# A change to a kernel

A Trainium2 kernel in raw Bass. Each change is traced through the code before it is run; then its result is given, and at the end why.

## The inputs

From the reference program:

~~~python
D_MODEL = 1024
BATCH = 1
SEQ = 512
DEPTH = 1
N_Q_HEADS = 16
N_KV_HEADS = 2
HEAD_DIM = 64
Q_PER_KV = N_Q_HEADS // N_KV_HEADS
WINDOW = 128
BLOCK = 128
ROPE_THETA = 500000.0
ROPE_DIM = HEAD_DIM // 4
ATTN_W = N_Q_HEADS * HEAD_DIM
KV_W = N_KV_HEADS * HEAD_DIM
CONV_CH = D_MODEL
CONV_WIDTH = 31
D_FF = 2816
PLE_DIM = 256
EPS = 1e-6
NEG_INF = -1e30
SPLIT_SIZES = (ATTN_W, KV_W, KV_W, 2 * CONV_CH, 2 * D_MODEL)
D_IN = sum(SPLIT_SIZES)
CHUNK = 64
MIX_WIDTH = D_MODEL
POOL_WIDTH = MIX_WIDTH // 2
POOL_WINDOWS = (2, 4, 8, 16)
POOL_GROUPS = len(POOL_WINDOWS)
POOL_GROUP_DIM = POOL_WIDTH // POOL_GROUPS
DN_WIDTH = MIX_WIDTH - POOL_WIDTH
DN_HEADS = 4
DN_HEAD_DIM = DN_WIDTH // DN_HEADS
CONV_K = 4
IN_COLS = POOL_WIDTH + 4 * DN_WIDTH + 2 * DN_HEADS
MEM_LEN = 256
XA_HEADS = 4
XA_HEAD_DIM = D_MODEL // XA_HEADS
D_FF_2 = 4 * D_MODEL
_drawn_inputs = setup_inputs
def setup_inputs(seed=0):
    out = dict(first_inputs(seed))
    for name, value in second_inputs(seed + 1).items():
        if name != "x":
            out[name + "_2"] = value
    return out
def setup_inputs(seed=0):
    import zlib
    import numpy as np
    out = dict(_drawn_inputs(seed))
    spreads = {}
    factors = {'q_norm': 8.0,
     'k_norm': 8.0,
     'sinks': 8.0,
     'dw_b': 4.417,
     'conv_ln_g': 2.899,
     'conv_ln_b': 8.0,
     'ffn2_norm': 2.922,
     'ple_gate_norm': 5.893,
     'a_log_2': 3.201,
     'dt_bias_2': 8.0,
     'dn_out_norm_g_2': 4.824,
     'norm_xattn_g_2': 8.0,
     'mem_norm_g_2': 8.0,
     'norm_mlp_g_2': 7.014}
    for name, (base, spread) in spreads.items():
        noise = np.random.default_rng([zlib.crc32(name.encode()), seed]).standard_normal(out[name].shape)
        drawn = base * np.exp(spread * noise) if base else spread * noise
        out[name] = __import__('jax').numpy.asarray(drawn.astype(out[name].dtype))
    for name, factor in factors.items():
        out[name] = (out[name] * factor).astype(out[name].dtype)
    return out
~~~

## The kernel

This version passes the check below. Parts that the changes do not touch are left out, as marked.

~~~python
import numpy as np
T, D = 512, 1024
EPS = 1e-6
NHEAD, NKV = 16, 2
DFF, DFF2, MEM = 2816, 4096, 256
DNH = 4
NEG = -1e30
def gain_layout():
    out, at = {}, 0
    for name, n in (("ffn1_norm", 8), ("mix_norm", 8), ("q_norm", 1), ("k_norm", 1), ("sinks", 16),
                    ("dw_w", 248), ("dw_b", 8), ("conv_ln_g", 8), ("conv_ln_b", 8), ("ffn2_norm", 8),
                    ("ple_norm", 8), ("ple_gate_norm", 8), ("norm_mix_g_2", 8), ("pool_scale_2", 4),
# ... lines 13 to 68 left out
    def tick(self, kind, *names, by=1):
        kind = f"{self.tag}_{kind}"
        self.count[kind] = self.count.get(kind, 0) + by
        for name in names:
            assert name not in self.book.new, name
            self.book.new[name] = kind, self.count[kind]
        return self.sem(kind), by
    def wait_ge(self, *name):
        if self.book.known is None:
            return
        kind, value = self.book.known[name]
        if self.met.get(kind, 0) < value:
            self.met[kind] = value
            self.e.wait_ge(self.sem(kind), value)
def build(nc, io, book, plan):
# ... lines 84 to 88 left out
    MUL, ADD, SUB = ALU.mult, ALU.add, ALU.subtract
    GL, GN = gain_layout()
    ctx = ExitStack()
    with ctx:
# ... lines 93 to 109 left out
        RAWS, WS = 3, 3
        Hh, Hl = glob("Hh", [128, 8, T], F32R), glob("Hl", [128, 8, T], F32R)
        LOW = cursor[0]
        cursor[0] += 16384
        whi = [glob(f"whi{i}", [128, 1024], F32R) for i in range(WS)]
        wlo = [glob(f"wlo{i}", [128, 1024], F32R) for i in range(WS)]
        PB = cursor[0]
# ... lines 117 to 119 left out
        scr = [glob(f"scr{i}", [128, T]) for i in range(6)]
        acc = glob("acc", [128, T])
        Rt = glob("Rt", [128, T])
# ... lines 123 to 130 left out
        ident, ones, epsc = cg[:, 0:128], cg[:, 128:256], cg[:, 256:257]
# ... lines 132 to 134 left out
        A_hi = {t: [at(f"{t}Ah0", LOW, [128, 8, T], F32R), at(f"{t}Ah1", PB + 16384, [128, 8, T], F32R)] for t in ("f1", "f2", "f3")}
        A_lo = {t: [at(f"{t}Al0", PB, [128, 8, T], F32R), at(f"{t}Al1", PB + 32768, [128, 8, T], F32R)] for t in ("f1", "f2", "f3")}
# ... lines 137 to 192 left out
        def cols(name, n):
            if name not in small_at:
                small_at[name] = small_next[0]
                small_next[0] += n
                assert small_next[0] <= 512
            return small[:, small_at[name]:small_at[name] + n]
        def gcol(name, j=0, n=1):
            a = GL[name][0] + j
            return gains[:, a:a + n]
        out_r = io["out"].rearrange("(j p) t -> p j t", p=128)
        x_r = io["x"].rearrange("(j p) t -> p j t", p=128)
        make = lambda kind: ctx.enter_context(nc.semaphore(f"s_{kind}"))
        pieces, ends, held_by, bank_of, starts_at = [], {}, {}, {}, [0]
        ring = list(range(8))
        blocks = {"f1": (8, 8, 6), "f2": (8, 8, 6), "f3": (8, 8, 8, 8)}
# ... lines 208 to 217 left out
        def ps(key):
            return banks[bank_of[key]]
# ... lines 220 to 232 left out
        def tensor_program(pe):
            e = pe.e
            def take(key, pin=False):
                b = ring.pop(0)
                if not pin:
                    ring.append(b)
                bank_of[key] = b
                if b in held_by:
                    pe.wait_ge("free", held_by[b])
                held_by[b] = key
                return banks[b]
            def piece(name, row, nk, cols, width=128):
                i = len(pieces)
                pieces.append({"name": name, "row": row, "nk": nk, "cols": cols, "width": width, "n": nk * width, "at": starts_at[0]})
                starts_at[0] += 128 * nk * width
                h = whi[i % WS][:, :].rearrange("p (k c) -> p k c", c=width)
                lo = wlo[i % WS][:, :].rearrange("p (k c) -> p k c", c=width)
                return i, h, lo
            def gemm(key, name, row, nk, cols, xh, xl, xn, k0=0, n=T, part=None, pin=False):
# ... lines 252 to 255 left out
                while k < nk:
                    m = min(8, nk - k)
                    i, h, lo = piece(name, row + k, m, cols)
                    pe.wait_ge("whi", i)
                    for kk in range(m):
                        at_ = k0 + k + kk
                        pe.wait_ge("hi", xn, at_)
# ... lines 263 to 266 left out
                        pe.wait_ge("wlo", i)
                        done = part != "first" and k + kk == nk - 1
                        ins = e.matmul(out, lo[:, kk, :], a, start=False, stop=done)
                    ins.then_inc(*pe.tick("gemm", ("piece", i), *([("gemm", key)] if k + m == nk and part != "first" else [])))
# ... lines 271 to 274 left out
            def gemm_two(keys, name, cols, xh, xl, xn):
                made = []
                for key, c in zip(keys, cols):
                    take(key)
                    made.append((key, *piece(name, 0, 8, [(c, 128)])))
                    ends[key] = len(pieces)
                for tiles in (range(7), (7,)):
                    for key, i, h, lo in made:
                        out = ps(key)[:, :]
                        pe.wait_ge("whi", i)
                        for k in tiles:
                            pe.wait_ge("hi", xn, k)
# ... lines 287 to 289 left out
                            pe.wait_ge("wlo", i)
                            ins = e.matmul(out, lo[:, k, :], xh[:, k, :], start=False, stop=k == 7)
                        if k == 7:
                            ins.then_inc(*pe.tick("gemm", ("piece", i), ("gemm", key)))
            def columns(key, src, into, nb=4, at_=0):
                for b in range(nb):
                    ins = e.matmul(into[:, at_ + b:at_ + b + 1], src[:, 128 * b:128 * b + 128], ones[:, 0:1], start=True, stop=True)
                ins.then_inc(*pe.tick("sums", ("cols", key)))
            def spread(key, c, up, pin=False):
                b = take(("R", key), pin)
                pe.wait_ge(*up)
                for k in range(c.shape[1]):
                    ins = e.matmul(b[:, 128 * k:128 * k + 128], c[:, k:k + 1].to_broadcast([128, 128]), ident, start=True, stop=True)
                ins.then_inc(*pe.tick("spread", ("spread", key)))
            def norm_columns(name, nb=4):
                b = take(("cols", name))
                pe.wait_ge("ld", "cg")
                pe.wait_ge("sum", name, 7)
                columns(name, acc, b, nb)
            def norm_R(name, nb=4):
                spread(name, cols(("r", name), nb), ("r", name))
            def ffn(tag, hname, xh, xl, wup, wdown, glu, hooks):
                for what, b in ffn_order(tag):
                    for f in range(f0[tag][b], f0[tag][b] + blocks[tag][b]) if what == "up" else ():
                        if glu:
                            gemm((tag, "g", f), wup, 0, 8, [(128 * f, 128)], xh, xl, hname)
                            if hooks:
                                hooks.pop(0)()
# ... lines 318 to 324 stand in the diff
            ffn("f1", "f1", Hh, Hl, "ffn1_wgu", "ffn1_wdown", True, [nothing, lambda: norm_columns("f1"), lambda: norm_R("f1")])
            def gated(j, part):
                gemm(("ca" if part == 0 else "cb", j), "w_in", 0, 8, [(1280 + 1024 * part + 128 * j, 128)], Hh, Hl, "mix", pin=part == 0)
                if part:
                    ring.append(bank_of["ca", j])
            gated(0, 0)
            norm_columns("mix")
            gated(0, 1)
            norm_R("mix")
            for j in range(1, 4):
                gated(j, 0)
                gated(j, 1)
            gemm("v", "w_in", 0, 8, [(1152, 128)], Hh, Hl, "mix")
            ssq, ssk = take("ssq", pin=True), take("ssk", pin=True)
            pe.wait_ge("ld", "c1")
            def rope_stats(tile):
                s, g = scr[3 + tile % 2], scr[tile % 2]
                pe.wait_ge("rope_sq", tile)
                for b in range(4):
                    into = ssk[:, 2 * b:2 * b + 2] if tile == 0 else ssq[:, 16 * b + 2 * tile - 2:16 * b + 2 * tile]
                    ins = e.matmul(into, s[:, 128 * b:128 * b + 128], cg[:, 257:259], start=True, stop=True)
                ins.then_inc(*pe.tick("sums", ("rope_ss", tile)))
                b2 = take(("perm", tile))
                pe.wait_ge("rope_g", tile)
                e.matmul(b2[:, :], perm, g[:, :], start=True, stop=True).then_inc(*pe.tick("perm", ("perm", tile)))
            for tile in range(9):
                gemm(("rope", tile), "w_in", 0, 8, [(64 * (tile - 1), 64), (448 + 64 * tile, 64)] if tile else [(1024, 128)], Hh, Hl, "mix")
                if tile == 0:
                    bv = take("vt")
                    pe.wait_ge("v")
                    for b in range(4):
                        ins = e.transpose(bv[:, 128 * b:128 * b + 128], scr[2][:, 128 * b:128 * b + 128], ident)
# ... lines 357 to 359 left out
                if tile == 4:
                    b = take(("R", "k"))
# ... lines 362 to 365 left out
                    ins.then_inc(*pe.tick("spread", ("spread", "k")))
# ... lines 367 to 427 left out
            for j in range(8):
# ... lines 429 to 435 left out
                if j == 7:
                    b = take(("cols", "lnv"))
                    pe.wait_ge("sum", "lnv", 7)
# ... lines 439 to 453 left out
            def e_columns():
                b = take(("cols", "e"))
                pe.wait_ge("sum", "e", 7)
# ... lines 457 to 498 left out
            ins.then_inc(*pe.tick("sums", ("bt",)))
# ... lines 500 to 505 left out
            def chunk(h):
# ... lines 507 to 512 left out
                for blk in range(4):
                    sl, sq = slice(128 * blk, 128 * blk + 128), slice(4 + 128 * blk, 132 + 128 * blk)
# ... lines 515 to 517 left out
                for blk in range(4):
                    sl, sq = slice(128 * blk, 128 * blk + 128), slice(4 + 128 * blk, 132 + 128 * blk)
# ... lines 520 to 579 left out
            def pool_out(g):
                b = take(("po", g))
                pe.wait_ge("whi", i_p)
                pe.wait_ge("hi", "pool", g)
# ... lines 584 to 586 left out
                pe.wait_ge("wlo", i_p)
# ... lines 588 to 660 left out
            def v_x(half, between):
                two = [take(("xv", half, 0)), take(("xv", half, 1))]
                for m in range(4):
# ... lines 664 to 666 left out
                    for kk in range(2):
                        k = 2 * m + kk
                        for a in range(2):
                            mt = slice(128 * a, 128 * a + 128)
                            pe.wait_ge("whi", i)
                            e.matmul(two[a][:, :], mh[:, k, mt], h[:, kk, :], start=k == 0, stop=False)
                            e.matmul(two[a][:, :], ml[:, k, mt], h[:, kk, :], start=False, stop=False)
                            pe.wait_ge("wlo", i)
                            ins = e.matmul(two[a][:, :], mh[:, k, mt], lo[:, kk, :], start=False, stop=k == 7)
                    ins.then_inc(*pe.tick("gemm", ("piece", i), *([("gemm", ("xv", half))] if m == 3 else [])))
# ... lines 677 to 693 left out
            def pv_x(h):
                pe.wait_ge("vm", h // 2)
                pe.wait_ge("PX", h, 1)
                for kk in range(2):
                    b = take(("xo_", h, kk))
# ... lines 699 to 703 left out
            norm_columns("xq")
            q_x(2)
            q_x(3)
            norm_columns("mem", 2)
            k_x(0)
            k_x(1)
            norm_R("mem", 2)
# ... lines 711 to 720 left out
            k_x(5)
            q_x(6)
            scores_x(2)
            q_x(7)
            k_x(6)
            k_x(7)
            turn_x(2)
            v_x(1, {1: lambda: scores_x(3)})
            turn_x(3)
            pv_x(2)
            pv_x(3)
# ... lines 732 to 739 stand in the diff
            def load(key, dst, src):
                e.dma_start(dst, src).then_inc(*sp.tick(f"ld_{key}", ("ld", key), by=16))
            def weights(upto):
                for i in range(before.get("at", 0), min(upto, len(plan))):
                    c, r = plan[i], i % RAWS
                    if i >= RAWS:
                        sp.wait_ge("whi", i - RAWS)
                        if not is_early(i - RAWS):
                            sp.wait_ge("wlo", i - RAWS)
                    n = c["n"]
                    src = io["w"][c["at"]:c["at"] + 128 * n].rearrange("(p f) -> p f", p=128)
                    e.dma_start(raw[r][:, 0:n], src).then_inc(*sp.tick(f"raw{r}", ("raw", i), by=16))
                    if is_early(i):
                        sp.wait_ge("kept", i)
                        sp.wait_ge("piece", i - WS)
                        e.dma_start(wlo[i % WS][:, 0:n].bitcast(F32), early_at(i)).then_inc(*sp.tick(f"lo{i % WS}", ("wlo", i), by=16))
                    before["at"] = i + 1
            def keep(m):
                i = early_pieces()[m]
                sp.wait_ge("lo2", m)
                e.dma_start(early_at(i), lo2[m % 2][:, :].bitcast(F32)).then_inc(*sp.tick(f"kept{m % 2}", ("kept", i), by=16))
            def make_early():
                for m, i in enumerate(early_pieces()):
                    weights(m + 6)
                    if m >= 2:
                        sp.wait_ge("hi2", m - 2)
# ... lines 766 to 768 left out
                    e.dma_start(raw2[m % 2][:, :], src).then_inc(*sp.tick(f"raw2{m % 2}", ("raw2", m), by=16))
# ... lines 770 to 779 left out
            make_early()
            weights(ends[last_down("f1")] + 2)
            sp.wait_ge("gemm", last_down("f1"))
            sp.wait_ge("kept", early_pieces()[-1])
            load("mask", P8[:, 0, :], io["mask"])
            weights(ends["cp", 7] + 2)
            sp.wait_ge("lo", "mo", 7)
            load("p", pin[:, :, :], io["p"].rearrange("(j p) t -> p j t", p=128))
            weights(ends[last_down("f2")] + 2)
            load("c2", c2[:, :], io["c2"])
            weights(ends["w2", 7] + 2)
# ... lines 791 to 800 stand in the diff
            def weights(upto):
                for i in range(before.get("at", 0), min(upto, len(plan))):
                    n = plan[i]["n"]
                    act.wait_ge("raw", i)
                    if i >= WS:
                        act.wait_ge("piece", i - WS)
                    e.copy(whi[i % WS][:, 0:n], raw[i % RAWS][:, 0:n]).then_inc(*act.tick("whi", ("whi", i)))
                    before["at"] = i + 1
            def after(key):
                weights(ends[key] + 2)
            def make_early(n):
                for m in range(before.get("early", 0), min(before.get("early", 0) + n, len(early_pieces()))):
# ... lines 813 to 815 left out
                    e.copy(hi2[:, :], raw2[m % 2][:, :]).then_inc(*act.tick("hi2", ("hi2", m)))
                    before["early"] = m + 1
            def high(dst, src, xn, k, *more):
                e.copy(dst, src).then_inc(*act.tick("hi", ("hi", xn, k), *more))
            def squares(name, j, src, n=T):
                if j >= 3:
                    act.wait_ge("sum", name, j - 2)
                d = acc[:, 0:n] if j == 0 else scr[3 + j % 2][:, 0:n]
                e.activation(d, src, AF.Square).then_inc(*act.tick("sq", ("sq", name, j)))
            def norm_tile(name, gname, j, src, hi, n=T):
                e.activation(hi[:, j, 0:n], src, AF.Copy, scale=gcol(gname, j)).then_inc(*act.tick("hi", ("hi", name, j)))
                squares(name, j, src, n)
            def deviation(key, n, scale, *frees):
                act.wait_ge("cols", key)
                e.activation(cols(("sd", key), n), ps(("cols", frees[0] if frees else key))[:, 0:n], AF.Sqrt, bias=epsc, scale=scale).then_inc(
                    *act.tick("sd", ("sd", key), ("free", ("cols", frees[0] if frees else key))))
            def norm_R(name, prev, n=T):
                act.wait_ge("spread", name)
                if prev:
                    act.wait_ge("R_done", prev)
                e.copy(Rt[:, 0:n], ps(("R", name))[:, 0:n]).then_inc(*act.tick("R", ("R", name), ("free", ("R", name))))
            def glu(tag, f):
                b = next(i for i in range(len(f0[tag])) if f < f0[tag][i] + blocks[tag][i])
                s = scr[f % 3]
# ... lines 840 to 844 left out
                high(A_hi[tag][b % 2][:, f - f0[tag][b], :], s[:, :], (tag, b), f - f0[tag][b])
            def ffn(tag, name, prev, glu_, following):
                for what, b in ffn_order(tag):
                    for f in range(f0[tag][b], f0[tag][b] + blocks[tag][b]) if what == "up" else ():
                        after((tag, "u", f))
                        if f == 0:
                            deviation(name, 4, 1.0 / D)
                            weights(ends[tag, "u", f] + 3)
                            norm_R(name, prev)
                        if tag == "f1" and f:
                            make_early(2)
                        glu_(tag, f)
                    for j in range(8) if what == "down" else ():
# ... lines 858 to 864 stand in the diff
            for j in range(3):
                e.dma_start(x[:, j, :], x_r[:, j, :]).then_inc(*act.tick(f"ld_x{j}", ("ld", f"x{j}"), by=16))
            weights(1)
            act.wait_ge("ld", "first")
            for j in range(8):
                act.wait_ge("ld", f"x{j}")
                e.activation(Hh[:, j, :], x[:, j, :], AF.Copy, scale=gcol("ffn1_norm", j)).then_inc(*act.tick("hi", ("hi", "f1", j)))
            weights(2)
            for j in range(8):
                squares("f1", j, x[:, j, :])
                if j == 3:
# ... lines 876 to 884 left out
            def sigmoid_gate(j):
                act.wait_ge("cb_r", j)
                s = scr[j % 3] if j < 4 else scr[3 + j % 2]
                e.activation(s[:, :], s[:, :], AF.Sigmoid).then_inc(*act.tick("sig", ("cb_s", j)))
            after(("cb", 0))
            deviation("mix", 4, 1.0 / D)
            norm_R("mix", "f1")
# ... lines 892 to 898 left out
            e.copy(scr[2][:, :], ps("v")[:, :]).then_inc(*act.tick("v", ("v",), ("free", "v")))
            def rope(tile):
                s, g = scr[3 + tile % 2], scr[tile % 2]
                act.wait_ge("gemm", ("rope", tile))
                if tile >= 2:
                    act.wait_ge("rope_ss", tile - 2)
                e.activation(s[:, :], ps(("rope", tile))[:, :], AF.Square).then_inc(*act.tick("rope_sq", ("rope_sq", tile)))
                if tile >= 2:
                    act.wait_ge("rope", tile - 2)
                e.activation(g[:, :], ps(("rope", tile))[:, :], AF.Copy, scale=gcol("q_norm" if tile else "k_norm")).then_inc(
                    *act.tick("rope_g", ("rope_g", tile), ("free", ("rope", tile))))
            def head_deviation(key, n, at_):
                c = rq[:, at_:at_ + 4 * n]
                act.wait_ge("hd_ss", key)
                e.activation(c, c, AF.Sqrt, bias=epsc, scale=1.0 / 64).then_inc(*act.tick("sd", ("hd_sd", key)))
# ... lines 914 to 925 left out
            def soft(i):
# ... lines 927 to 934 left out
                for u in range(2):
                    for par in range(2):
                        h = 2 * u + par
                        b = ps(("sc", i, par))
                        ins = e.activation(P4[:, h, lo:256], b[:, 256 * u + lo:256 * u + 256], AF.Exp, bias=nm[:, h:h + 1],
                                           scale=fac[:, h:h + 1], accum_out=sm[:, h:h + 1])
# ... lines 941 to 949 left out
            def turn(i):
# ... lines 951 to 953 left out
                for kb in range(1 if n == 0 else 0, 2):
                    act.wait_ge("tr", i, kb)
                    e.copy(PT[:, kb, :, 2 * (i % 2):2 * (i % 2) + 2, :], ps(("tr", i, kb))[:, :].rearrange("p (h a c) -> p h a c", h=2, a=2)).then_inc(
                        *act.tick("pt", ("pt", i, kb), ("free", ("tr", i, kb))))
            def pv(i):
# ... lines 959 to 962 left out
                e.copy(aoh[:, j:j + 2, 128 * n:128 * n + 128], ps(("pv", i))[:, 0:256].rearrange("p (j c) -> p j c", j=2)).then_inc(*act.tick("hi", *names))
# ... lines 964 to 986 left out
            def ln_silu(j):
                act.wait_ge("ln", j)
                e.activation(upad[:, j, 32:544], upad[:, j, 32:544], AF.Silu, bias=gcol("conv_ln_b", j), scale=gcol("conv_ln_g", j)).then_inc(*act.tick("silu", ("c", j)))
# ... lines 990 to 997 left out
            for j in range(8):
                after(("ap", j))
                if j == 3:
                    act.wait_ge("cols", "ln")
                    e.activation(cols("mu", 4), ps(("cols", "ln"))[:, 0:4], AF.Copy, scale=1.0 / D).then_inc(*act.tick("sd", ("mu",), ("free", ("cols", "ln"))))
# ... lines 1003 to 1092 left out
                e.activation(cols(("sd", key), 16), ps(("cols", key))[:, 0:16], AF.Sqrt, bias=epsc, scale=1.0).then_inc(
                    *act.tick("sd", ("sd", key), ("free", ("cols", key))))
# ... lines 1095 to 1164 left out
            def turn_T(lv):
                for h in range(4):
# ... lines 1167 to 1169 left out
                    e.copy(flat(Tm, h), ps(("tt", lv, h))[:, :]).then_inc(*act.tick("Tm", ("Tm", lv, h), ("free", ("tt", lv, h))))
            def level(lv):
                for h in range(4):
# ... lines 1173 to 1175 left out
                    e.copy(flat(Xm, h), ps(("ix", lv, h))[:, :]).then_inc(*act.tick("Xm", ("Xm", lv, h), ("free", ("ix", lv, h))))
# ... lines 1177 to 1204 left out
            def pool_out(g):
                act.wait_ge("gemm", ("po", g))
                act.wait_ge("pl", 3)
                e.activation(scr[po[g]][:, :], ps(("po", g))[:, :], AF.Copy, scale=gcol("pool_scale_2", g)).then_inc(
# ... lines 1209 to 1215 left out
            for h in range(4):
                act.wait_ge("u", h)
                e.copy(flat(u_, h), ps(("u", h))[:, :]).then_inc(*act.tick("u", ("u_", h), ("free", ("u", h))))
# ... lines 1219 to 1224 left out
            def on_square(c):
# ... lines 1226 to 1228 left out
                e.activation(scr[c % 2][:, :], ps(("o", c))[:, :], AF.Square).then_inc(*act.tick("sq", ("on_sq", c)))
            def on_high(c):
                deviation(("on", c), 4, 1.0 / 128)
            def yd_high(c):
                act.wait_ge("on", c)
                names = [("hi", "yd", h) for h in range(4)] if c == 3 else []
                e.copy(Ydh[:, :, 128 * c:128 * c + 128], scr[4 + c % 2][:, :].rearrange("p (h c) -> p h c", h=4)).then_inc(*act.tick("hi", ("ydh", c), *names))
# ... lines 1236 to 1254 left out
            def q_x(j):
# ... lines 1256 to 1258 left out
                e.copy(qx[:, j, :], ps(("xq", j))[:, :]).then_inc(*act.tick("qx", ("qx", j), ("free", ("xq", j))))
            def soft_x(h):
# ... lines 1261 to 1264 left out
                for n in range(4):
                    ins = e.activation(P[h % 2][:, n, :], ps(("xs", h, n // 2))[:, 256 * (n % 2):256 * (n % 2) + 256], AF.Exp,
                                       bias=nm[:, n:n + 1], scale=cols("r16", 4)[:, n:n + 1], accum_out=sm[:, n:n + 1])
                    if n % 2:
                        ins.then_inc(*act.tick("soft", ("free", ("xs", h, n // 2)), *([("xexp", h)] if n == 3 else [])))
            def turn_x(h):
                for mb in range(2):
# ... lines 1272 to 1274 left out
                    e.copy(PX[h % 2][:, mb, :], ps(("xt", h, mb))[:, :]).then_inc(*act.tick("PX", ("PX", h, mb), ("free", ("xt", h, mb))))
# ... lines 1276 to 1279 left out
            def v_x(half):
                act.wait_ge("gemm", ("xv", half))
                act.wait_ge("r", "mem")
                for a in range(2):
                    e.activation(vm[:, a, 512 * half:512 * half + 512], ps(("xv", half, a))[:, :], AF.Copy,
                                 scale=cols(("r", "mem"), 2)[:, a:a + 1]).then_inc(
# ... lines 1286 to 1334 left out
            for j in range(8):
                after(("xo", j))
                act.wait_ge("x", "xo", j)
                if j == 0:
                    act.wait_ge("gemm", ("xq", 7))
                    act.wait_ge("cols", "mem")
                norm_tile("f3", "norm_mlp_g_2", j, x[:, j, :], Hh)
            def sqrelu(tag, f):
                b = f // 8
                act.wait_ge("sq_s", f)
                if b >= 2:
                    act.wait_ge("gemm", (tag, "d", b - 2, 7))
                high(A_hi[tag][b % 2][:, f % 8, :], scr[2 * (f % 2)][:, :], (tag, b), f % 8)
            def to_last(j):
# ... lines 1349 to 1356 stand in the diff
            def weights(upto):
                for i in range(before.get("at", 0), min(upto, len(plan))):
                    n = plan[i]["n"]
                    h, src = whi[i % WS][:, 0:n], raw[i % RAWS][:, 0:n]
                    if not is_early(i):
                        dve.wait_ge("raw", i)
                        dve.wait_ge("whi", i)
                        if i >= WS:
                            dve.wait_ge("piece", i - WS)
                        e.tensor_tensor(wlo[i % WS][:, 0:n], src, h.bitcast(F32), SUB).then_inc(*dve.tick("wlo", ("wlo", i)))
                    before["at"] = i + 1
# ... lines 1368 to 1375 left out
            def after(key):
                weights(ends[key] + 2)
            def low(dst, src, hi, xn, k, *more):
                dve.wait_ge("hi", xn, k)
                e.tensor_tensor(dst, src, hi.bitcast(F32), SUB).then_inc(*dve.tick("lo", ("lo", xn, k), *more))
            def add_square(name, j, n=T):
                dve.wait_ge("sq", name, j)
                if j > 1:
                    dve.wait_ge("sum", name, j - 1)
                e.tensor_tensor(acc[:, 0:n], acc[:, 0:n], scr[3 + j % 2][:, 0:n], ADD).then_inc(*dve.tick("sum", ("sum", name, j)))
            def low_scaled(name, gname, j, src, hi, lo, n=T):
                dve.wait_ge("hi", name, j)
                e.scalar_tensor_tensor(out=lo[:, j, 0:n], in0=src, scalar=gcol(gname, j), in1=hi[:, j, 0:n].bitcast(F32), op0=MUL, op1=SUB).then_inc(
                    *dve.tick("lo", ("lo", name, j)))
            def norm_tile(name, gname, j, src, hi, lo, n=T):
                low_scaled(name, gname, j, src, hi, lo, n)
                if j:
                    add_square(name, j, n)
            def reciprocal(key, n):
                dve.wait_ge("sd", key)
                e.reciprocal(cols(("r", key), n), cols(("sd", key), n)).then_inc(*dve.tick("r", ("r", key)))
                return cols(("r", key), n)
            def times_R(out, src, kind, *names, n=T):
                return e.tensor_tensor(out, src, Rt[:, 0:n], MUL).then_inc(*dve.tick(kind, *names))
            def glu(tag, f, rest=lambda: None, final=False):
                b = next(i for i in range(len(f0[tag])) if f < f0[tag][i] + blocks[tag][i])
                s, k = scr[f % 3], f - f0[tag][b]
                dve.wait_ge("R", tag)
# ... lines 1404 to 1415 left out
            def add_down(tag, b, j, scale):
                xj = x[:, j, :]
                dve.wait_ge("gemm", (tag, "d", b, j))
                if b:
                    dve.wait_ge("x", tag, b - 1, j)
                e.scalar_tensor_tensor(out=xj, in0=ps((tag, "d", b, j))[:, :], scalar=scale, in1=xj, op0=MUL, op1=ADD).then_inc(
                    *dve.tick("x", ("x", tag, b, j), ("free", (tag, "d", b, j))))
# ... lines 1423 to 1449 left out
            def conv(n):
                for at_ in range(conv_at[0], min(conv_at[0] + n, 248)):
# ... lines 1452 to 1454 left out
                    if k == 0:
                        dve.wait_ge("cb_u", j)
                        e.tensor_scalar(a, src, wk, gcol("dw_b", j), MUL, ADD).then_inc(*dve.tick("conv", ("conv", j, 0)))
                    else:
                        dve.wait_ge("conv", j, k - 1)
                        e.scalar_tensor_tensor(out=a if k < 30 else upad[:, j, 32:544], in0=src, scalar=wk, in1=a, op0=MUL, op1=ADD).then_inc(
                            *dve.tick("conv", ("conv", j, k)))
                    if k == 30 and j % 2:
                        dve.wait_ge("conv", j, 30)
                        if j == 1:
                            dve.wait_ge("cols", "mix")
                            e.tensor_tensor(acc[:, :], upad[:, 0, 32:544], upad[:, 1, 32:544], ADD).then_inc(*dve.tick("sum", ("csum", 1)))
                        else:
                            for i in (j - 1, j):
                                dve.wait_ge("csum", i - 1)
                                e.tensor_tensor(acc[:, :], acc[:, :], upad[:, i, 32:544], ADD).then_inc(
                                    *dve.tick("sum", ("csum", i), *([("conv_sum",)] if i == 7 else [])))
                    conv_at[0] = at_ + 1
            def gate(j):
                s = scr[j % 3] if j < 4 else scr[3 + j % 2]
                dve.wait_ge("R", "mix")
# ... lines 1476 to 1505 left out
            def rope(tile):
# ... lines 1507 to 1516 left out
                e.tensor_tensor(dst, g[:, :], r[:, :], ADD).then_inc(*dve.tick("rope", ("rope", tile)))
            def head_norm(key, ss):
# ... lines 1519 to 1525 left out
                e.reciprocal(rq[:, at_:at_ + 4 * n], rq[:, at_:at_ + 4 * n]).then_inc(*dve.tick("head", ("hd1", key)))
# ... lines 1527 to 1538 left out
                    e.tensor_tensor(kd[:, :], kr[:, :], ps(("R", "k"))[:, :], MUL).then_inc(*dve.tick("head", ("kd",), ("free", ("R", "k"))))
# ... lines 1540 to 1607 left out
            mu_bank = lambda: ps(("R", "ln_mu"))[:, :]
# ... lines 1609 to 1619 left out
                e.tensor_tensor(u, u, ps(("R", "ln_r"))[:, :], MUL).then_inc(*dve.tick("ln", *names))
# ... lines 1621 to 1747 left out
                e.scalar_tensor_tensor(out=qkv[:, i, 4:516], in0=qkv[:, i, 4:516], scalar=sc, in1=ps(("R", ("qk", i)))[:, :], op0=MUL, op1=MUL).then_inc(
                    *dve.tick("qk", ("qk", i), ("free", ("R", ("qk", i)))))
# ... lines 1750 to 1948 left out
            def on_unit(c):
# ... lines 1950 to 1958 left out
                dve.wait_ge("spread", ("on", c))
                dve.wait_ge("on_z", c)
                e.tensor_tensor(scr[4 + c % 2][:, :], scr[4 + c % 2][:, :], ps(("R", ("on", c)))[:, :], MUL).then_inc(
# ... lines 1962 to 1966 left out
            def new_state(c):
                cur, nxt = St[c % 2], St[(c + 1) % 2]
                dve.wait_ge("kv", c)
                if c == 0:
                    dve.wait_ge("lo", "pool", 3)
                    dve.wait_ge("hi", "pool", 3)
# ... lines 1973 to 2000 left out
            for j in range(8):
                after(("w2", j))
                dve.wait_ge("sq", "mix2", j)
# ... lines 2004 to 2007 left out
            def k_x(j):
                names = [("kT", j), ("free", ("xk", j))] + ([("R_done", "mem")] if j == 7 else [])
                dve.wait_ge("R", "mem")
# ... lines 2011 to 2021 left out
            def scale_x(h):
                sm, rd = (cols((w, h), 4) for w in ("xsm", "xrd"))
                dve.wait_ge("xexp", h)
                e.reciprocal(rd, sm).then_inc(*dve.tick("soft", ("xrd", h)))
# ... lines 2026 to 2076 left out
            for j in range(8):
                after(("xo", j))
                dve.wait_ge("sq", "xq", j)
# ... lines 2080 to 2082 left out
                norm_tile("f3", "norm_mlp_g_2", j, x[:, j, :], Hh, Hl)
            def sqrelu(f):
                b, s, v = f // 8, scr[2 * (f % 2)], scr[1]
                dve.wait_ge("R", "f3")
                dve.wait_ge("gemm", ("f3", "u", f))
                times_R(v[:, :], ps(("f3", "u", f))[:, :], "glu", ("sq_v", f), ("free", ("f3", "u", f)), *([("R_done", "f3")] if f == 31 else []))
# ... lines 2089 to 2091 left out
                if b >= 2:
                    dve.wait_ge("gemm", ("f3", "d", b - 2, 7))
                low(A_lo["f3"][b % 2][:, f % 8, :], s[:, :], A_hi["f3"][b % 2][:, f % 8, :], ("f3", b), f % 8)
            for what, b in ffn_order("f3"):
                for f in range(8 * b, 8 * b + 8) if what == "up" else ():
                    after(("f3", "u", f))
                    if f == 0:
                        reciprocal("f3", 4)
                    sqrelu(f)
                for j in range(8) if what == "down" else ():
                    after(("f3", "d", b, j))
# ... lines 2103 to 2118 stand in the diff
            e.memset(upad[:, :, 0:32], 0.0).then_inc(*pool.tick("zero", ("up0",)))
            pool.wait_ge("gemm", ("pg", 7))
            pool.wait_ge("x", "pg", 7)
            e.memset(qkv[:, :, 0:4], 0.0).then_inc(*pool.tick("zero", ("qkv0",)))
            e.memset(up[:, :, 0:16], 0.0).then_inc(*pool.tick("zero", ("up1",)))
            pool.wait_ge("ld", "c2")
# ... lines 2125 to 2130 stand in the diff
            tensor_program(Engine(e, "pe", book, make))
        if plan is None:
            plan = pieces
        @block.sync
        def _(e):
            sync_program(Engine(e, "sp", book, make))
        @block.scalar
        def _(e):
            scalar_program(Engine(e, "act", book, make))
        @block.vector
        def _(e):
# ... lines 2142 to 2146 left out
    return pieces
def declare(nc, arrays):
    from concourse import mybir
    io = {n: nc.dram_tensor(f"in_{n}", a, mybir.dt.float32, kind="ExternalInput").ap() for n, a in arrays.items()}
    io["out"] = nc.dram_tensor("out_0", (D, T), mybir.dt.float32, kind="ExternalOutput").ap()
    return io
def kernel(**inputs):
# ... lines 2154 to 2181 left out
    for c in plan:
        rows = weights[c["name"]][128 * c["row"]:128 * (c["row"] + c["nk"])]
        got = [np.zeros((rows.shape[0], n), np.float32) if f is None else rows[:, f:f + n] for f, n in c["cols"]]
        piece = got[0] if len(got) == 1 else np.concatenate(got, axis=1)
# ... lines 2186 to 2192 left out
~~~

## The check

Each version is built for the chip and then run in the instruction-level simulator with its race detector on. The run must end, and the outputs must be finite and agree with the reference within bounds. A version can fail by a data race, a semaphore race, a deadlock, NaN or inf, wrong values, a read of memory that it has not written, or a refusal by the build. The simulator fills memory that was never written with NaN and refuses most reads of bytes that still belong to an earlier tile.

## Change 1, to the kernel above

~~~diff
--- before.py
+++ after.py
@@ -318,7 +318,7 @@
                         gemm((tag, "u", f), wup, 0, 8, [((DFF if glu else 0) + 128 * f, 128)], xh, xl, hname)
                         if hooks:
                             hooks.pop(0)()
-                    for j in range(8) if what == "down" else ():
+                    for j in range(7 if (tag, b) == ("f3", 3) else 8) if what == "down" else ():
                         k0 = f0[tag][b]
                         gemm((tag, "d", b, j), wdown, k0, blocks[tag][b], [(128 * j, 128)], A_hi[tag][b % 2], A_lo[tag][b % 2], (tag, b))
             nothing = lambda: None
@@ -732,8 +732,45 @@
             for j in range(8):
                 gemm(("xo", j), "w_xo_2", 0, 8, [(128 * j, 128)], axh, axl, "ax")
             ffn("f3", "f3", Hh, Hl, "w_up_2", "w_down_2", False, [lambda: norm_columns("f3"), lambda: norm_R("f3")])
-            norm_columns("last")
-            norm_R("last")
+            i, w_h, w_l = piece("w_down_2", 24, 8, [(896, 128)])
+            ends["f3", "d", 3, 7] = len(pieces)
+            lh, ll = A_hi["f3"][1], A_lo["f3"][1]
+            for half in range(2):
+                take(("last", half))
+            into = [take(("cols", "last", b))[:, 0:1] for b in range(4)]
+            def last_tile(half, ks):
+                out, s = ps(("last", half))[:, 0:256], slice(256 * half, 256 * half + 256)
+                pe.wait_ge("whi", i)
+                for k in ks:
+                    e.matmul(out, w_h[:, k, :], lh[:, k, s], start=k == 0, stop=False)
+                    e.matmul(out, w_h[:, k, :], ll[:, k, s], start=False, stop=False)
+                    pe.wait_ge("wlo", i)
+                    ins = e.matmul(out, w_l[:, k, :], lh[:, k, s], start=False, stop=k == 7)
+                if ks[-1] == 7:
+                    ins.then_inc(*pe.tick("gemm", ("gemm", ("last", half)), *([("piece", i)] if half else [])))
+            def first_columns(half):
+                pe.wait_ge("sum", "last", 6)
+                for b in (2 * half, 2 * half + 1):
+                    e.matmul(into[b], acc[:, 128 * b:128 * b + 128], ones[:, 0:1], start=True, stop=False)
+            def last_columns(half):
+                pe.wait_ge("last_sq", half)
+                for b in (2 * half, 2 * half + 1):
+                    ins = e.matmul(into[b], scr[4][:, 128 * b:128 * b + 128], ones[:, 0:1], start=False, stop=True)
+                ins.then_inc(*pe.tick("sums", ("cols", ("last", half))))
+            def last_R(half, which="last"):
+                spread((which, half), cols(("r", "last"), 4)[:, 2 * half:2 * half + 2], ("r", ("last", half)))
+            last_tile(0, range(8))
+            last_tile(1, range(4))
+            first_columns(0)
+            last_columns(0)
+            last_tile(1, range(4, 6))
+            last_R(0)
+            last_tile(1, range(6, 8))
+            first_columns(1)
+            last_R(0, "pool")
+            last_columns(1)
+            last_R(1)
+            last_R(1, "pool")
         def sync_program(sp):
             e = sp.e
             before = {}
@@ -791,10 +828,12 @@
             sp.wait_ge("gemm", ("w2", 7))
             load("mem", mem[:, :, :], io["mem"].rearrange("(j p) t -> p j t", p=128))
             weights(len(plan))
-            for j in range(8):
-                sp.wait_ge("out", j)
-                e.dma_start(out_r[:, j, :], x[:, j, :]).then_inc(*sp.tick("out", ("stored", j), by=16))
-            sp.wait_ge("stored", 7)
+            for half in range(2):
+                s = slice(256 * half, 256 * half + 256)
+                for j in (0, 2, 3, 1, 4, 5, 6, 7):
+                    sp.wait_ge("out", j, half)
+                    e.dma_start(out_r[:, j, s], x[:, j, s]).then_inc(*sp.tick("out", ("stored", j, half), by=16))
+            sp.wait_ge("stored", 7, 1)
         def scalar_program(act):
             e = act.e
             before = {}
@@ -858,7 +897,7 @@
                         after((tag, "d", b, j))
                         if tag == "f1":
                             make_early(1)
-                        if b == len(blocks[tag]) - 1:
+                        if b == len(blocks[tag]) - 1 and (tag, j) != ("f3", 7):
                             act.wait_ge("x", tag, b, j)
                             following(j)
             e.dma_start(gains[:, 0:8], io["gains"][:, 0:8]).then_inc(*act.tick("ld_gains", ("ld", "first"), by=16))
@@ -1349,8 +1388,29 @@
                 if j == 0:
                     act.wait_ge("cols", "f3")
                 squares("last", j, x[:, j, :])
+                if j < 2:
+                    e.activation(x[:, j, :], x[:, j, :], AF.Copy, scale=gcol("final_norm_g_2", j)).then_inc(*act.tick("hi", ("xg", j)))
+            def last_square(half):
+                s = slice(256 * half, 256 * half + 256)
+                act.wait_ge("x", ("last", half))
+                act.wait_ge("sum", "last", 5)
+                e.activation(scr[4][:, s], x[:, 7, s], AF.Square).then_inc(*act.tick("sq", ("last_sq", half)))
+            def last_deviation(half):
+                act.wait_ge("cols", ("last", half))
+                for b in (2 * half, 2 * half + 1):
+                    ins = e.activation(cols(("sd", "last"), 4)[:, b:b + 1], ps(("cols", "last", b))[:, 0:1], AF.Sqrt, bias=epsc, scale=1.0 / D)
+                ins.then_inc(*act.tick("sd", ("sd", ("last", half))))
+            def last_R(half):
+                act.wait_ge("spread", ("pool", half))
+                act.wait_ge("R_done", "f3")
+                e.copy(Rt[:, 256 * half:256 * half + 256], ps(("R", ("pool", half)))[:, 0:256]).then_inc(*act.tick("R", ("R", ("pool", half))))
             ffn("f3", "f3", "mem", sqrelu, to_last)
-            deviation("last", 4, 1.0 / D)
+            last_square(0)
+            last_deviation(0)
+            last_square(1)
+            last_R(0)
+            last_deviation(1)
+            last_R(1)
         def vector_program(dve):
             e = dve.e
             before = {}
@@ -2103,16 +2163,33 @@
                     if b == 0:
                         dve.wait_ge("x", "xo", j)
                         dve.wait_ge("sq", "f3", j)
-                    add_down("f3", b, j, 1.0)
-                    if b == 3 and j:
-                        add_square("last", j)
-            reciprocal("last", 4)
-            dve.wait_ge("spread", "last")
-            dve.wait_ge("sq", "last", 7)
-            for j in range(8):
-                xj = x[:, j, :]
-                e.scalar_tensor_tensor(out=xj, in0=xj, scalar=gcol("final_norm_g_2", j), in1=ps(("R", "last"))[:, :], op0=MUL, op1=MUL).then_inc(
-                    *dve.tick("out", ("out", j)))
+                    if (b, j) != (3, 7):
+                        add_down("f3", b, j, 1.0)
+                        if b == 3 and j:
+                            add_square("last", j)
+            def last_add(half):
+                xj = x[:, 7, 256 * half:256 * half + 256]
+                dve.wait_ge("gemm", ("last", half))
+                dve.wait_ge("x", "f3", 2, 7)
+                e.tensor_tensor(xj, xj, ps(("last", half))[:, 0:256], ADD).then_inc(*dve.tick("x", ("x", ("last", half)), ("free", ("last", half))))
+            def last_reciprocal(half):
+                c = slice(2 * half, 2 * half + 2)
+                dve.wait_ge("sd", ("last", half))
+                e.reciprocal(cols(("r", "last"), 4)[:, c], cols(("sd", "last"), 4)[:, c]).then_inc(*dve.tick("r", ("r", ("last", half))))
+            def scaled(half, *tiles):
+                s = slice(256 * half, 256 * half + 256)
+                dve.wait_ge("spread", ("last", half))
+                for j in tiles:
+                    dve.wait_ge("sq", "last", j) if j < 7 else dve.wait_ge("last_sq", half)
+                    e.scalar_tensor_tensor(out=x[:, j, s], in0=x[:, j, s], scalar=gcol("final_norm_g_2", j), in1=ps(("R", ("last", half)))[:, 0:256], op0=MUL, op1=MUL).then_inc(
+                        *dve.tick("out", ("out", j, half)))
+            last_add(0)
+            last_reciprocal(0)
+            scaled(0, 2, 3)
+            last_add(1)
+            scaled(0, 4, 5, 6, 7)
+            last_reciprocal(1)
+            scaled(1, 2, 3, 4, 5, 6, 7)
         def pool_program(pool):
             e = pool.e
             pool.wait_ge("gemm", last_down("f1"))
@@ -2125,6 +2202,12 @@
             for h in range(4):
                 pool.wait_ge("a0", h)
                 e.tensor_tensor(aT[:, h, :, :], aT[:, h, :, :], inclT.unsqueeze(1).to_broadcast([128, 4, 128]), MUL).then_inc(*pool.tick("aT", ("aT", h)))
+            for half in range(2):
+                s = slice(256 * half, 256 * half + 256)
+                pool.wait_ge("R", ("pool", half))
+                for j in range(2):
+                    pool.wait_ge("xg", j)
+                    e.tensor_tensor(x[:, j, s], x[:, j, s], Rt[:, s], MUL).then_inc(*pool.tick("out", ("out", j, half)))
         block = ctx.enter_context(nc.Block())
         @block.tensor
         def _(e):
~~~

### Trace

1. Hunks, in order.
 - PE `ffn`: the f3 block 3 down loop stops at j=6.
 - PE tail: one piece (row 24, columns 896 to 1023), two banks for halves of tile 7, four banks for column sums, and four spreads, `("last", h)` and `("pool", h)`.
 - SP: sixteen half-tile stores on one `out` count.
 - ACT `ffn`: `following(7)` is skipped for f3.
 - ACT tail: x tiles 0 and 1 are scaled in place; half squares go into scr[4]; half deviations go into `("sd","last")`; `Rt` halves are copied.
 - DVE: tile 7 is added by halves, the reciprocal is done by halves, and tiles 2 to 7 are scaled.
 - Pool: tiles 0 and 1 are multiplied by `Rt`, with a new `out` count.

2. Does the piece match the removed gemm? The old call was `gemm(..., wdown, k0, 8, [(128 * j, 128)]...)`, with k0 = 24 and j = 7. The new one is `piece("w_down_2", 24, 8, [(896, 128)])`, at the same place in the order. `ends["f3", "d", 3, 7]` is set for both remaining `after((tag, "d", b, j))` calls. `A_hi["f3"][1]` is block 3's buffer, since 3 % 2 = 1. Identical data.

3. `last_tile` has no wait on `("hi", ("f3", 3), k)`. The gemm for j=0 already ran `pe.wait_ge("hi", xn, at_)` for that block on this same queue; the matching low wait falls in left-out lines. `whi` and `wlo` of piece i are waited for. `("piece", i)` is ticked only after half 1, k=7, the last reader.

4. Banks. Is a bank taken while still held? `take` pops the front of the ring and appends. If all eight banks are back in the ring, the tail takes, in order: last0, last1, cols0..3, R last0, R pool0, R last1, R pool1. The preceding seven takes are (f3,d,3,0..6).
 - last0 gets an older bank.
 - last1 gets d0's bank, cols0..3 get those of d1..d4, R last0 gets d5's and R pool0 gets d6's. Each is freed by `add_down`, still run for j 0 to 6.
 - The ninth take, R last1, meets last0's bank. It waits `("free", ("last", 0))`, ticked in `last_add(0)`.
 - The tenth meets last1's bank, freed by `last_add(1)`.
 The cols and R names are never freed, but no eleventh take comes. The returns of some pinned banks are in left-out lines.

5. Accumulation. `first_columns` opens a group in `into[b]` with start=True, and `last_columns` closes it with start=False. Other starts fall between: those of the pool spread for half 0. The Trainium skill states that a starting matmul clears written-bits for its whole bank over the quadrants it writes. Each `into[b]` has a separate bank, as have last0 and last1, so no group loses its bits. The two 128-column spreads in one bank each overwrite disjoint columns and never accumulate; cleared bits leave the data.

6. Bank collisions. ACT reads cols0 and cols1 in `last_deviation(0)` while PE may write last1: different banks. DVE reads R last0 while PE writes R pool0: different banks. ACT alone reads the pool banks. DVE's read of last0 precedes its `free` tick, which precedes R last1's write. None overlaps.

7. scr[4]. `squares("last", 5)` wrote scr[3 + 1] = scr[4]; DVE reads it in add_square 5. `last_square` waits `("sum", "last", 5)` before overwriting. Square 6 sits in scr[3] and does not conflict. PE reads columns 0:256 after `last_sq` 0, while ACT's second square writes 256:512. `acc` is complete at `("sum", "last", 6)`, which is what PE awaits. The sum is tiles 0 to 6 plus tile 7, the full 1024 rows.

8. x hazards.
 - Tiles 0 and 1: `following(j)` comes after `act.wait_ge("x", tag, b, j)`. ACT squares, then scales in place on its FIFO queue. Can the in-place write pass the square's read? The Trainium skill gives ScalarE a strict FIFO queue, and both stream the same addresses in order, so likely not, though no wait stands between them. Pool waits `xg` and DVE never touches these tiles again.
 - Tiles 2 to 6: DVE waits `("sq", "last", j)`, which itself followed add_down's tick, so the same-engine read-after-write is covered too.
 - Tile 7: `last_add` waits `("x", "f3", 2, 7)`. The square waits `("x", ("last", half))`. Scaling waits `last_sq`.
 The result is x·gain·R on both routes, within rounding.

9. Rt. ACT's copy waits `R_done` f3, ticked by DVE at f=31, the final Rt reader of f3. Half 1 writes columns 256:512 while Pool reads 0:256. Pool reads only SBUF operands, so its PSUM prohibition is respected. Does DVE read `Rt` later? `scaled` uses PSUM `("R", ("last", half))` instead.

10. Names. `spread((which, half), ...)` ticks `("spread", ("last", 0))` and takes `("R", ("last", 0))`; DVE uses both spellings. `("cols", ("last", half))`, `("sd", ("last", half))` and `("r", ("last", half))` each have one tick and matching waits. The removed `("x","f3",3,7)` and `("sq","last",7)` have no printed reader left. `("r","last")` and `("sd","last")` keep four columns each, so `small` does not grow.

11. Progress across queues.
 - PE computes last0 and four k tiles of last1. DVE adds half 0, ACT squares it, and PE sums columns 0 and 1. ACT takes the root and DVE inverts.
 - PE does k 4, 5, then `last_R(0)`, whose wait `r` 0 needs nothing later on PE. DVE scales tiles 2 and 3, then blocks at `gemm` last1; PE reaches that after k 6, 7 with no wait on DVE's later work.
 - ACT's `last_square(1)` follows `last_add(1)`. PE's pool spread 0 precedes its wait for `last_sq` 1. ACT then reads pool 0, takes root 1, DVE inverts, and PE spreads last1 and pool1.
 - Both freed banks were released by then. No cycle.

12. Stores. SP waits for each `("out", j, half)`: j 0 and 1 from Pool, others from DVE. Pool's order (0,0),(1,0),(0,1),(1,1) and SP's 0,2,3,1 agree. The final wait is for 16·16 = 256, the sum of all stores, so no partial count satisfies it. Each single-engine count rises in that engine's order.

13. Operands: DVE's add and scaling each take one PSUM tensor; ACT's square-root bias is `epsc`. `final_norm_g_2` is read on ACT for the first time; the load of the remaining gains is left out, but ACT reads later gains such as `norm_mlp_g_2` beforehand.

14. Weighing: no fault follows from the printed lines. The riskiest access is PE overwriting last0's bank with R last1, closed by `("free", ("last", half))` in `last_add`. Unseen pin returns and gain loads are the residual risk. The forecast is a pass.

Verdict before the run: it passes the check (chance of passing: 86 in 100).

### Result

The version passed the check. It also gave the right result on a Trainium2 chip.

## Why change 1 passed

A near version failed with a data race:

~~~text
PsumBankConflict: PSUM bank conflict (core 0): Activation READ(ps1) and the earlier DVE READ(ps1) both use PSUM bank 1, partitions 0-31, and nothing orders them: the earlier instruction is DVE instruction #1730 and engine Activation is only synchronized with DVE instructions through #1728.
[cut]
~~~

From that version to this one:

~~~diff
--- before.py
+++ after.py
@@ -758,6 +758,6 @@
                     ins = e.matmul(into[b], scr[4][:, 128 * b:128 * b + 128], ones[:, 0:1], start=False, stop=True)
                 ins.then_inc(*pe.tick("sums", ("cols", ("last", half))))
-            def last_R(half):
-                spread(("last", half), cols(("r", "last"), 4)[:, 2 * half:2 * half + 2], ("r", ("last", half)))
+            def last_R(half, which="last"):
+                spread((which, half), cols(("r", "last"), 4)[:, 2 * half:2 * half + 2], ("r", ("last", half)))
             last_tile(0, range(8))
             last_tile(1, range(4))
@@ -768,6 +768,8 @@
             last_tile(1, range(6, 8))
             first_columns(1)
+            last_R(0, "pool")
             last_columns(1)
             last_R(1)
+            last_R(1, "pool")
         def sync_program(sp):
             e = sp.e
@@ -1400,12 +1402,12 @@
                 ins.then_inc(*act.tick("sd", ("sd", ("last", half))))
             def last_R(half):
-                act.wait_ge("spread", ("last", half))
+                act.wait_ge("spread", ("pool", half))
                 act.wait_ge("R_done", "f3")
-                e.copy(Rt[:, 256 * half:256 * half + 256], ps(("R", ("last", half)))[:, 0:256]).then_inc(*act.tick("R", ("R", ("last", half))))
+                e.copy(Rt[:, 256 * half:256 * half + 256], ps(("R", ("pool", half)))[:, 0:256]).then_inc(*act.tick("R", ("R", ("pool", half))))
             ffn("f3", "f3", "mem", sqrelu, to_last)
             last_square(0)
             last_deviation(0)
+            last_square(1)
             last_R(0)
-            last_square(1)
             last_deviation(1)
             last_R(1)
@@ -2203,5 +2205,5 @@
             for half in range(2):
                 s = slice(256 * half, 256 * half + 256)
-                pool.wait_ge("R", ("last", half))
+                pool.wait_ge("R", ("pool", half))
                 for j in range(2):
                     pool.wait_ge("xg", j)
~~~

The most breakable place is the final 1/rms factor, which two engines read from PSUM. DVE's `scaled` reads `ps(("R", ("last", half)))`, while ACT copies the factor to `Rt` for Pool, which cannot touch PSUM. Nothing orders those two reads. The passing version has PE write the factor twice: `last_R(0, "pool")` and `last_R(1, "pool")` each `take` a second bank, and ACT copies `ps(("R", ("pool", half)))`.

In the near version ACT's copy read `ps(("R", ("last", half)))`, the bank that `scaled` reads. Its message names Activation READ(ps1) and the earlier DVE READ(ps1) in bank 1, with Activation synchronized only through DVE #1728 and not #1730. The copy and a `scalar_tensor_tensor` in `scaled` are the likely pair; the message gives no source line.

The rule comes from the message and the PSUM skill page, which agree: two engines on one bank and quadrant collide, reads against reads included. The page measured wrong data and status 1004 on trn2; no chip run of the near version is shown. Bank reuse is closed too: the last two spreads meet the banks of `("last", 0)` and `("last", 1)`, whose `free` ticks come from `last_add`.

The trace in hindsight. The forecast was right. Step 6 decided it: DVE reads R last0, and "ACT alone reads the pool banks"; step 9 adds that `scaled` uses the `("R", ("last", half))` banks. Step 14 put the greatest risk on PE reusing last0's bank; the near run failed instead at the shared ACT and DVE read that step 6 had closed. Recounted: ten takes in the tail, the ninth meeting last0's bank and the tenth last1's, given eight banks in the ring; sixteen stores of 16 make 256. Step 3 (low-part wait), step 4 (pinned returns) and step 13 (gain load, and ACT's first use of that gain) lean on left-out lines; the pass settles these doubts for this build and run.

To carry over. When a change makes a second engine read a PSUM result, check whether anything orders its read against the first engine's read of that bank and quadrant; two unordered reads collide, and a separate bank for each reader removes the conflict.
